# A change to a kernel

A Trainium2 kernel in raw Bass. Each change is traced through the code before it is run; then its result is given, and at the end why.

## The inputs

From the reference program:

~~~python
D_MODEL = 1024
BATCH = 1
SEQ = 256
DEPTH = 1
RET_HEADS = 8
RET_DK = 64
RET_DV = 128
RET_CHUNK = 128
ROPE_BASE = 10000.0
SB_HEADS = 8
SB_DH = 64
SB_BLOCK = 128
PEER_HEADS = 8
N_KEYS = 128
N_EXPERTS = N_KEYS * N_KEYS
PEER_TOPK = 16
PEER_DKEY = 256
PEER_CHUNK = 128
EPS = 1e-6
RET_QK = RET_HEADS * RET_DK
RET_V = RET_HEADS * RET_DV
SB_W = SB_HEADS * SB_DH
IN_SIZES = (RET_QK, RET_QK, RET_V, RET_V, SB_W, SB_W, SB_W, D_MODEL, D_MODEL)
IN_WIDTH = sum(IN_SIZES)
D_MIX = D_MODEL
ATTN_HEADS = 8
ATTN_HD = 64
ATTN_W = ATTN_HEADS * ATTN_HD
MOBA_BLOCK = 256
MOBA_TOPK = 3
Q_BLOCK = 128
REC_HEADS = 4
REC_DK = 128
REC_DV = 128
REC_W = REC_HEADS * REC_DK
REC_VW = REC_HEADS * REC_DV
REC_CHUNK = 64
PEER_NKEYS = 128
PEER_N = PEER_NKEYS * PEER_NKEYS
PEER_TOKEN_BLOCK = 128
NORM_EPS = 1e-6
IN_WIDTHS = [ATTN_W, ATTN_W, ATTN_W, REC_W, REC_W, REC_VW, REC_VW]
IN_COLS = sum(IN_WIDTHS)
IN_SPLITS = [int(c) for c in np.cumsum(IN_WIDTHS)[:-1]]
def setup_inputs(seed=0):
    out = dict(first_inputs(seed))
    for name, value in second_inputs(seed + 1).items():
        if name != "x":
            out[name + "_2"] = value
    return out
def setup_inputs(seed=0):
    import zlib
    import numpy as np
    out = dict(_drawn_inputs(seed))
    spreads = {}
    factors = {'ret_q_norm': 3.087,
     'ret_k_norm': 3.537,
     'ret_group_norm': 3.331,
     'sb_q_norm': 4.626,
     'sb_k_norm': 4.966,
     'rec_norm_g_2': 3.239,
     'norm2_g_2': 5.721}
    for name, (base, spread) in spreads.items():
        noise = np.random.default_rng([zlib.crc32(name.encode()), seed]).standard_normal(out[name].shape)
        drawn = base * np.exp(spread * noise) if base else spread * noise
        out[name] = __import__('jax').numpy.asarray(drawn.astype(out[name].dtype))
    for name, factor in factors.items():
        out[name] = (out[name] * factor).astype(out[name].dtype)
    return out
~~~

## The kernel

This version passes the check below. Parts that the changes do not touch are left out, as marked.

~~~python
from contextlib import ExitStack
import numpy as np
import concourse.bass as bass
from concourse import mybir
P = 128
F32 = mybir.dt.float32
F16 = mybir.dt.float16
F32R = mybir.dt.float32r
U32 = mybir.dt.uint32
ALU = mybir.AluOpType
ACT = mybir.ActivationFunctionType
AX = mybir.AxisListType
D = 1024
S = 256
TT = S // P
KC = D // P
EPS = 1e-6
HEADS = 8
HD = 64
RDV = 128
# ... lines 21 to 28 left out
IN1 = [("rq", 0, 512), ("rk", 512, 512), ("rv", 1024, 1024), ("sq", 3072, 512), ("sk", 3584, 512),
       ("sv", 4096, 512), ("rg", 2048, 1024), ("gb", 5632, 1024), ("ga", 4608, 1024)]
# ... lines 31 to 68 left out
NORM_GROUPS = (((0, 2),), ((0, 2),), ((0, 2),), ((0, 2),), ((0, 1), (1, 2)))
TURN_BANK = ((0, 1, 2, 3), (0, 1, 2, 3), (6, 7, 0, 2), (0, 1, 2, 3))
SCALE_BANK = (6, 7, 3, 7)
RAW_AT = 22528
# ... lines 73 to 80 stand in the diff
    for s in range(len(IN1_SLOTS)):
        if s == len(IN1_SLOTS) - 1:
            steps.append(("sb_split", 0))
        steps.append(("proj", s))
        for i in range(4):
            if s == HEADNORM[i]:
                steps.append(("headnorm", i))
            if s == HEADNORM[i] + (4 if i < 2 else 3):
# ... lines 89 to 108 stand in the diff
def schedule2():
    steps = []
    for s in range(len(IN2_SLOTS)):
        def pairs(late):
            return [h for h in range(PAIRS) if SCORES_AT[h] + late == s]
        level = s - LEVEL_AT[0] if s in LEVEL_AT else None
        if s == LEVEL_AT[-1] + 1:
            steps.append(("rec_level", 8))
        for h in pairs(1):
            steps.append(("m_norm", h))
        if level is not None:
            steps.append(("rec_factors", level + 1))
        if s == len(IN2_SLOTS) - 1:
            steps.append(("rec_norm", 0))
            steps.append(("proj_half", s))
            for h in pairs(2):
                steps.append(("m_values", h))
        steps.append(("proj", s))
        if s == 1:
            steps.append(("rec_prep", 0))
        if s == 2:
            steps.append(("rec_sums", 0))
        if s == 3:
            steps.append(("rec_decay", 1))
        if s < len(IN2_SLOTS) - 1:
            for h in pairs(2):
                steps.append(("m_values", h))
        if level is not None:
            steps.append(("rec_level", level))
            steps.append(("rec_take", level))
        if s == 12:
            steps.append(("rec_values", 0))
        for h in pairs(1):
            steps.append(("m_turn", h))
        for h in pairs(0):
            steps.append(("m_scores", h))
        if level is not None and level + 2 <= 8:
            steps.append(("rec_decay", level + 2))
    steps.append(("rec_gate", 0))
    return steps
def block_program(nc, weights, const1, const2, gains, keys_in, x, out):
    with ExitStack() as ctx:
        def sb(name, shape, dt=F32):
            return ctx.enter_context(nc.sbuf_tensor(name, shape, dt))
        def over_at(name, base, at, shape, dt=F32):
            return nc.alloc_sbuf_tensor_at(name, shape, dt, offset=offset_of[base] + at)
        def sem(name):
            return ctx.enter_context(nc.semaphore(name))
# ... lines 157 to 175 left out
        ps = ctx.enter_context(nc.psum_tensor("ps", [P, 8, 512], F32))
# ... lines 177 to 183 left out
        scale = scale_row.rearrange("p (t c) -> p t c", t=TT)
# ... lines 185 to 205 left out
        at = 0
        xs, at = carve(at, TT, D)
        raw1 = {}
        for n, _, w in IN1:
            raw1[n], at = carve(at, TT, w)
        tmpA, at = carve(at, TT, 512)
        tmpB_at = at
        tmpB, at = carve(at, TT, 512)
        headsT1 = {}
# ... lines 215 to 217 left out
        c1, at = carve(at, const1.shape[1])
        retm, at = carve(at, 2, 384)
        rety, _ = carve(TT * D, TT, HEADS, RDV)
        sbt_at = at
        sbt, at = carve(at, 2, 6, 384)
        keys1, at = carve(at, 2, NKEY)
# ... lines 224 to 226 left out
        sbT, _ = carve(start + 4 * TT * 512, HEADS // 2, S)
# ... lines 228 to 241 left out
        dmask = col(HEADS * 384).rearrange("p (h c) -> p h c", h=HEADS)
        tri = col(P)
        ones = col(P)
# ... lines 245 to 249 left out
        at = TT * D
# ... lines 251 to 256 left out
        c2, at = carve(at, const2.shape[1])
        ml, at = carve(at, 2, 384)
        mpT, at = carve(at, 2, 384)
        cum, at = carve(at, REC_H, TT, P)
        kk, at = carve(at, REC_H, TT, P)
        dlt, at = carve(at, REC_H, TT, P)
        qL, at = carve(at, REC_H, TT, P)
        kL, at = carve(at, REC_H, TT, P)
        qL2, _ = carve(0, REC_H, TT, P)
        kL2, _ = carve(REC_H * S, REC_H, TT, P)
        Ssum, at = carve(at, TT, REC_H, P)
        Sx, at = carve(at, REC_H, P)
        ry, at = carve(at, TT, REC_H, P)
        rt, at = carve(at, TT, REC_H, P)
# ... lines 271 to 316 left out
        dve_step = sem("dve_step")
# ... lines 318 to 339 left out
        hTc = sem("head_transposed_copied")
        rs_ready = sem("ret_scores_ready")
        rm_ready = sem("ret_masked_ready")
        rv_ready = sem("ret_values_ready")
        rv_copied = sem("ret_values_copied")
# ... lines 345 to 351 left out
        z_ready = sem("sb_scores_ready")
        ln_ready = sem("sb_log_ready")
        stay_ready = sem("sb_stay_ready")
        later_ready = sem("sb_later_ready")
        arg_ready = sem("sb_arg_ready")
        wexp_ready = sem("sb_exp_ready")
        w_ready = sem("sb_weights_ready")
        so_ready = sem("sb_out_ready")
        so_copied = sem("sb_out_copied")
# ... lines 361 to 395 left out
        for b in (1, 2):
            peer.append({n: sem(f"peer{b}_{n}") for n in (
# ... lines 398 to 403 left out
        def part(k, u):
            w = D // NORM_PARTS[k]
            return slice(u * w, (u + 1) * w)
        def bank(i, a=0, b=512):
            return ps[:, i, a:b]
# ... lines 409 to 419 stand in the diff
            def load(k, j):
                sp.dma_start(ring[:, j, :], weights[k * RING + j]).then_inc(slot_in[j], 16)
            def load_x(half):
                c = slice(half * 512, (half + 1) * 512)
# ... lines 424 to 449 left out
        def _(pool):
            def lows(first, end, places):
                with pool.Fori(first, end) as k:
                    for j in places:
                        pool.wait_ge(hi_ready[j], k + 1)
                        pool.tensor_tensor(wlo[:, j, :], ring[:, j, :], whi[:, j, :].bitcast(F32), ALU.subtract)\
                            .then_inc(lo_ready[j], 1)
            for j in range(2):
                pool.wait_ge(hi_ready[j], 1)
                pool.tensor_tensor(wlo[:, j, 512:], ring[:, j, 512:], whi[:, j, 512:].bitcast(F32), ALU.subtract)\
                    .then_inc(lo_ready[j], 1)
            for j in range(2, RING):
                pool.wait_ge(hi_ready[j], 1)
                pool.tensor_tensor(wlo[:, j, :], ring[:, j, :], whi[:, j, :].bitcast(F32), ALU.subtract)\
# ... lines 464 to 477 left out
        def _(pe):
# ... lines 479 to 602 left out
            def rows(h):
                return slice(HD * (h % 2), HD * (h % 2) + HD)
# ... lines 605 to 607 left out
                turns(2, 3)
            def out_unit(lhs, i, u, free, **how):
                def last_turned():
# ... lines 611 to 616 stand in the diff
                        if i == 0:
                            first_unit()
                        elif i < FIRST_GATE:
                            natural(H, HALVES * i, i, (proj_copied, i - 1) if i >= 2 else None)
                        else:
                            columns(H, HALVES * i, i, (proj_copied, i - 1) if i < FIRST_GATE + 2 else (gate_scaled, i - 1 - FIRST_GATE))
                    elif what == "scale":
                        pe.wait_ge(hready, 2)
                        scale_turns(0)
                    elif what == "headT":
                        name = ("rq", "rk", "sq", "sk")[i]
                        pe.wait_ge(hready, i + 1)
                        for r in range(2):
                            if i:
                                pe.wait_ge(hTc, 2 * i + r - 1)
# ... lines 632 to 638 stand in the diff
                        if i == 0:
# ... lines 640 to 690 stand in the diff
                    columns((sbhi, sblo), FIRST["sb"] + u, u, (gate_scaled, gates - 1 + u) if u < 2 else (ya_used, u - 1),
# ... lines 692 to 698 stand in the diff
                for u in range(4):
                    out_unit((mhi, mlo), 0, u, (o_used, u - 1) if u >= 2 else (ya_used, 7 + u),
                             left=None if u else (high_at(mix_hi, 0), left_at(LEFT["mix"])))
            base2 = FIRST_GATE
            def unit_taken(i):
                return col_copied if IN2_COLUMNS[i] else proj_copied, IN2_DONE[i] + (0 if IN2_COLUMNS[i] else base2)
            def pair_values(i):
# ... lines 706 to 709 left out
                for k, at, q in ((0, slice(0, S), slice(0, S)), (1, slice(S, S + P), slice(P, S))):
                    for h in range(2):
                        c = (2 * i + h) * HD
                        mm = pe.matmul(ps[rows(h), 1, q], raw2["va"][:, k, c:c + HD], mpT[:, h, at], start=k == 0, stop=k == 1,
                                       skip_group_check=True)
                mm.then_inc(m_out, 1)
            def attention2():
                for what, i in schedule2():
# ... lines 718 to 727 left out
                    elif what == "m_scores":
# ... lines 729 to 732 left out
                        for t in range(TT):
                            for h in range(2):
                                q, kT = colT["qa"][rows(h), i, :], colT["ka"][rows(h), i, :]
                                if t == 0:
                                    mm = pe.matmul(bank(PAIR_BANK + h, 0, P), q[:, 0:P], kT[:, 0:P], start=True, stop=True)
                                else:
                                    mm = pe.matmul(bank(PAIR_BANK + h, P, P + S), q[:, P:S], kT, start=True, stop=True)
# ... lines 740 to 804 left out
            def experts(b, keys):
# ... lines 806 to 826 left out
                for h in range(1, HEADS + 1):
# ... lines 828 to 835 left out
                    if h:
# ... lines 837 to 842 left out
                        for t in range(TT):
                            for c in range(2):
                                kT = keys[:, c if b == 0 else 2 * g + c, :]
# ... lines 846 to 860 left out
                def low_beside_tile(j, b):
                    for kc in range(KC):
                        c = slice(kc * P, (kc + 1) * P)
                        pe.matmul(bank(b), whi[:, j, c], hboth[:, :, kc, :], start=kc == 0, stop=False, skip_group_check=True)
                        mm = pe.matmul(bank(b, 0, S), wlo[:, j, c], hhi[:, kc, :], start=False, stop=kc == KC - 1,
                                       skip_group_check=True)
# ... lines 867 to 986 left out
        def _(eng):
            steps = [0]
            def settle(ins):
                steps[0] += 1
                ins.then_inc(act_step, 1)
                eng.wait_ge(act_step, steps[0])
# ... lines 993 to 1008 left out
            def highs_to(end):
                for m in range(split[0], end):
# ... lines 1011 to 1013 left out
                    eng.activation(whi[:, m % RING, :], ring[:, m % RING, :], ACT.Copy).then_inc(hi_ready[m % RING], 1)
                split[0] = end
            def turned(k):
                for b in range(4):
                    eng.wait_ge(ret_gated, 4 * k + b + 1)
                    eng.activation(hhi[:, 2 * b:2 * b + 2, :], bank(b).rearrange("p (j c) -> p j c", j=2), ACT.Copy)\
# ... lines 1020 to 1032 left out
            def rows(h):
                return slice(HD * (h % 2), HD * (h % 2) + HD)
# ... lines 1035 to 1038 left out
            def attention1():
                for what, i in schedule1():
                    if what == "proj":
# ... lines 1042 to 1047 left out
                        if name in squares1:
                            for t in range(TT):
                                eng.activation(squares1[name][:, t, off:off + SC], out[:, t, :], ACT.Square, scale=token_scale(t))\
                                   .then_inc(hsq, 1)
                        if i < FIRST_GATE:
                            eng.activation(raw1[name][:, 0, off:off + SC], out[:, 0, :], ACT.Copy, scale=token_scale(0))
                            eng.activation(raw1[name][:, 1, off:off + SC], out[:, 1, :], ACT.Copy, scale=token_scale(1))\
# ... lines 1055 to 1059 left out
                    elif what == "headnorm":
                        eng.wait_ge(hsum, i + 1)
                        eng.activation(stat[:, 7, :], stat[:, 5, :], ACT.Sqrt, bias=eps[:, 0:1], scale=1.0 / HD).then_inc(hstd, 1)
                    elif what == "headT":
                        name = ("rq", "rk", "sq", "sk")[i]
# ... lines 1065 to 1075 stand in the diff
                    elif what == "ret_norm" and i == 4:
                        eng.wait_ge(rg_var, 1)
# ... lines 1078 to 1096 stand in the diff
                highs_to(FIRST["sb"] + 2 + RING)
                turned(0)
                highs_to(FIRST["ret"] + RING)
                for b in range(4):
                    highs_to(FIRST["ret"] + HALVES * (b + 1) + RING)
                    eng.wait_ge(mix_ready, b + 1)
                    eng.activation(mhi[:, 2 * b:2 * b + 2, :], bank(b).rearrange("p (j c) -> p j c", j=2), ACT.Copy).then_inc(mix_hi, 1)
                residual_squares(0)
            def attention2():
                base = FIRST_GATE
                for what, i in schedule2():
                    if what == "proj_half":
                        highs_to(FIRST["in2"] + HALVES * i + 1 + RING)
                    elif what == "proj":
                        name, off = IN2_SLOTS[i]
                        if IN2_COLUMNS[i]:
# ... lines 1113 to 1117 left out
                            if name == "fr":
# ... lines 1119 to 1121 left out
                                for h in (2 * i, 2 * i + 1):
                                    f = colT["fr"][:, h, :]
                                    eng.activation(f, f, ACT.Identity, bias=lbs[:, 6, h:h + 1], scale=lbs[:, 7, h:h + 1])\
                                       .then_inc(fr_bound, 1)
                        else:
                            eng.wait_ge(slot_used, FIRST["in2"] + HALVES * (i + 1))
                            out, func = bank(4 + i % 2).rearrange("p (t c) -> p t c", t=2), FUNC.get(name, ACT.Copy)
                            eng.activation(raw2[name][:, 0, off:off + SC], out[:, 0, :], func, scale=token_scale(0))
                            eng.activation(raw2[name][:, 1, off:off + SC], out[:, 1, :], func, scale=token_scale(1))\
                               .then_inc(proj_copied, 1)
                            highs_to(FIRST["in2"] + HALVES * (i + 1) + RING)
                    elif what == "m_scores":
                        eng.wait_ge(m_max, i + 1)
                        for h in range(2):
                            for t in range(TT):
                                c = slice(0, P) if t == 0 else slice(P, P + S)
                                eng.activation(ml[:, h, c], ml[:, h, c], ACT.Exp, bias=mstat(h, 0, t),
                                               accum_out=mstat(h, 1, t)).then_inc(m_exp, 1)
                    elif what == "m_norm":
                        eng.wait_ge(m_rec, i + 1)
                        for h in range(2):
                            for t in range(TT):
                                c = slice(0, P) if t == 0 else slice(P, P + S)
                                eng.activation(ml[:, h, c], ml[:, h, c], ACT.Copy, scale=mstat(h, 2, t)).then_inc(m_prob, 1)
                    elif what == "m_turn":
# ... lines 1147 to 1149 left out
                        eng.activation(mpT, ps[:, 0:2, 0:384], ACT.Copy).then_inc(m_Tc, 1)
                    elif what == "m_values":
                        eng.wait_ge(m_out, i + 1)
                        eng.activation(chi[:, i, :], bank(1, 0, S), ACT.Copy).then_inc(c_hi, 1)
                    elif what == "rec_prep":
                        eng.wait_ge(fr_bound, REC_H)
                        eng.activation(dlt.rearrange("p h t c -> p (h t c)"), colT["fr"].rearrange("p h c -> p (h c)"),
                                       ACT.Ln).then_inc(g_log, 1)
                    elif what == "rec_decay":
                        eng.wait_ge(g_dlt, i)
                        if i < 8:
                            v, h = level(dlt, i)
                            eng.activation(v[:, :, h:], v[:, :, h:], ACT.Exp)
                            eng.activation(v[:, :, 0:h], v[:, :, 0:h], ACT.Exp, scale=-1.0).then_inc(g_exp, 1)
                        else:
                            eng.activation(dlt[:, :, 0, :], dlt[:, :, 0, :], ACT.Exp, scale=-1.0)
                            eng.activation(dlt[:, :, 1, :], cum[:, :, 1, :], ACT.Exp).then_inc(g_exp, 1)
                    elif what == "rec_level" and i == 8:
                        eng.wait_ge(g_s, TT * 8 + 1)
                        eng.activation(Sx.rearrange("p h c -> p (h c)"), bank(6), ACT.Copy).then_inc(g_sx, 1)
# ... lines 1170 to 1179 left out
                for b in range(2):
                    eng.wait_ge(t_ready, 4 + b + 1)
                    eng.activation(chi[:, 4 + 2 * b:6 + 2 * b, :], bank(6 + b).rearrange("p (j c) -> p j c", j=2),
                                   ACT.Copy).then_inc(t_copied, 1)
                highs_to(FIRST["out2"] + RING)
                residual_squares(1)
            def experts(b):
                n = peer[b]
                first_q, first_u, first_v = FIRST[f"q{b + 1}"], FIRST[f"u{b + 1}"], FIRST[f"v{b + 1}"]
                def high(m, j, k=0):
                    eng.wait_ge(slot_in[j], k * 16 + 16 * (m // RING + 1))
                    eng.wait_ge(slot_used, k * RING + (m - RING + 1))
                    eng.activation(whi[:, j, :], ring[:, j, :], ACT.Copy).then_inc(hi_ready[j], 1)
# ... lines 1193 to 1222 left out
                def take_low(k, j):
                    b = BESIDE_BANK[j // 2]
                    eng.activation(act[:, bass.ds(k * RING + j, 2), :], ps[:, b:b + 2, S:2 * S], ACT.Copy).then_inc(n["u_low"], 1)
# ... lines 1226 to 1241 left out
                def left(p, j):
                    eng.activation(shi[:, j, :, :], act[:, bass.ds(p * 2, 2), :], ACT.Copy).then_inc(n["shi_ready"], 1)
# ... lines 1244 to 1248 left out
                eng.activation(esel[:, :, 2, :, :].rearrange("p t h k -> p t (h k)"),
                               esel[:, :, 2, :, :].rearrange("p t h k -> p t (h k)"), ACT.Exp).then_inc(n["exp_ready"], 1)
# ... lines 1251 to 1283 left out
                if b == 0:
# ... lines 1285 to 1289 left out
                    eng.activation(lbs[:, 4:6, :], lbs[:, 2:4, :], ACT.Exp).then_inc(g_lbe, 1)
# ... lines 1291 to 1296 left out
            def first_right_half(j):
                eng.wait_ge(slot_in[j], 16)
                eng.activation(whi[:, j, 512:], ring[:, j, 512:], ACT.Copy).then_inc(hi_ready[j], 1)
# ... lines 1300 to 1344 left out
        def _(eng):
            steps = [0]
            def tick(ins):
                steps[0] += 1
                ins.then_inc(dve_step, 1)
            def settle(ins):
                tick(ins)
                eng.wait_ge(dve_step, steps[0])
# ... lines 1353 to 1356 left out
            def sums(k, g):
# ... lines 1358 to 1361 left out
                eng.tensor_scalar(stat[:, 1, a:b], stat[:, 1, a:b], 1.0 / D, EPS, ALU.mult, ALU.add).then_inc(nvar, 1)
# ... lines 1363 to 1366 left out
            def raw_low(k, b, lo, hi):
                eng.wait_ge(n_hi, KC * k + 2 * b + 2)
                for c in (2 * b, 2 * b + 1):
                    j = c % 2
                    last = eng.scalar_tensor_tensor(lo[:, c, :], bank(TURN_BANK[k][b], j * S, (j + 1) * S), gcol[:, k, c:c + 1],
                                                    hi[:, c, :].bitcast(F32), ALU.mult, ALU.subtract)
                last.then_inc(left_ready, 1)
            def scale_rows(k):
                eng.wait_ge(nrec, NORM_AT[k] + 1)
                eng.tensor_copy(scale, stat[:, 3, 0:TT].unsqueeze(2).to_broadcast([P, TT, P])).then_inc(nscale, 1)
            def take_scale(k):
                eng.wait_ge(nR, k + 1)
                settle(eng.tensor_copy(scale_row, bank(SCALE_BANK[k], 0, S)))
# ... lines 1380 to 1386 left out
            def normed_lows(i):
                for b in range(4):
                    c = slice(2 * b, 2 * b + 2)
                    eng.wait_ge(xh_ready, 4 * i + b + 1)
                    eng.tensor_tensor(hlo[:, c, :], turned(b), hhi[:, c, :].bitcast(F32), ALU.subtract).then_inc(xl_ready, 1)
            def rest(b, src, hi=hhi, lo=hlo):
                c = slice(2 * b, 2 * b + 2)
                eng.tensor_tensor(lo[:, c, :], src, hi[:, c, :].bitcast(F32), ALU.subtract).then_inc(left_ready, 1)
            def rows(h):
                return slice(HD * (h % 2), HD * (h % 2) + HD)
            def turned(i):
                return bank(i).rearrange("p (j c) -> p j c", j=2)
            def over(ap, n):
                return ap.unsqueeze(2).to_broadcast([P, ap.shape[1], n])
            def attention1():
                eng.wait_ge(left_ready, LEFT["in1"] + 4)
                for k in range(2):
                    tick(eng.tensor_tensor(rope_gain[:, k], rope[:, :, 2 * k:2 * k + 2, :],
                                           hgain[:, k:k + 1, :].unsqueeze(2).to_broadcast([P, TT, 2, HD]), ALU.mult))
                tick(eng.tensor_scalar(head_gain[:, 0], hgain[:, 2, :], HD ** -0.5, None, ALU.mult))
                tick(eng.tensor_copy(head_gain[:, 1], hgain[:, 3, :]))
# ... lines 1408 to 1411 left out
                R = scale_row.unsqueeze(1).to_broadcast([P, 2, S])
                for what, i in schedule1():
# ... lines 1414 to 1416 left out
                        eng.tensor_tensor(gateT[name][:, off // P:off // P + 2, :], bank(4 + i % 2).rearrange("p (j t) -> p j t", j=2),
                                          R, ALU.mult).then_inc(gate_scaled, 1)
                        if i in DVE_SPLITS:
                            high_copy(HALVES * i + 1 + RING)
# ... lines 1421 to 1427 stand in the diff
                        high_copy(HALVES * i + 1 + RING)
                    elif what == "headnorm":
                        name = ("rq", "rk", "sq", "sk")[i]
                        X = tiles(raw1[name])
# ... lines 1432 to 1434 left out
                        eng.tensor_reduce(stat[:, 5, :], tiles(squares1[name]), AX.X, ALU.add).then_inc(hsum, 1)
                        eng.wait_ge(hstd, i + 1)
                        settle(eng.reciprocal(head_scale, stat[:, 7, :]))
                        eng.wait_ge(proj_copied, HEADNORM[i] + 1)
                        settle(eng.tensor_tensor(X, X, over(head_scale, HD), ALU.mult))
                        if i < 2:
                            X4, A4 = (v.rearrange("p (t h) c -> p t h c", t=TT) for v in (X, tiles(tmpA)))
                            cs, sn = (rope_gain[:, i, :, k:k + 1, :].to_broadcast([P, TT, HEADS, HD]) for k in range(2))
                            for t in range(TT):
                                tick(eng.tensor_tensor(turned_sin[t], X4[:, t], sn[:, t], ALU.mult))
                            settle(eng.tensor_tensor(A4, X4, cs, ALU.mult))
                            H2 = HD // 2
                            for t in range(TT):
                                x, a, s = X4[:, t], A4[:, t], turned_sin[t]
                                tick(eng.tensor_tensor(x[:, :, 0:H2], a[:, :, 0:H2], s[:, :, H2:HD], ALU.subtract))
                                last = eng.tensor_tensor(x[:, :, H2:HD], a[:, :, H2:HD], s[:, :, 0:H2], ALU.add)
                                if t == 0:
                                    tick(last)
                        else:
                            last = eng.tensor_tensor(X, X, head_gain[:, i - 2:i - 1, :].to_broadcast([P, 16, HD]), ALU.mult)
# ... lines 1455 to 1468 stand in the diff
                            eng.wait_ge(dve_step, steps[0])
                            tick(eng.tensor_tensor(Y, Y, over(stat[:, 5, :], RDV), ALU.subtract))
                        elif i == 2:
                            eng.wait_ge(dve_step, steps[0])
                            tick(eng.tensor_tensor(A, Y, Y, ALU.mult))
                        elif i == 3:
                            eng.wait_ge(dve_step, steps[0])
                            settle(eng.tensor_reduce(stat[:, 4, :], A, AX.X, ALU.add))
                            eng.tensor_scalar(stat[:, 5, :], stat[:, 4, :], 1.0 / RDV, EPS, ALU.mult, ALU.add)\
                               .then_inc(rg_var, 1)
                        elif i == 5:
                            eng.wait_ge(rg_std, 1)
# ... lines 1481 to 1505 stand in the diff
                    for c in (2 * b, 2 * b + 1):
                        x = bank(b, c % 2 * S, (c % 2 + 1) * S)
                        last = eng.scalar_tensor_tensor(x, x, ret_gain[:, c:c + 1], gateT["rg"][:, c, :], ALU.mult, ALU.mult)
                    last.then_inc(ret_gated, 1)
# ... lines 1510 to 1532 left out
                for u in range(4):
                    c = slice(2 * u, 2 * u + 2)
# ... lines 1535 to 1537 left out
                    eng.tensor_tensor(turned(u), turned(u), mixed[:, c, :], ALU.add).then_inc(mix_ready, 1)
# ... lines 1539 to 1542 left out
            def residual(i):
                k = 2 * i + 1
                for u in range(4):
                    if u:
                        raw_low(k, u - 1, rlo, rhi)
                    c = slice(u * SC, (u + 1) * SC)
                    eng.wait_ge(slot_used, FIRST[f"out{i + 1}"] + HALVES * (u + 1))
                    eng.tensor_tensor(xres[:, :, c], xres[:, :, c], bank(4 + u % 2).rearrange("p (t c) -> p t c", t=TT),
                                      ALU.add).then_inc(o_used, 1)
# ... lines 1552 to 1557 left out
            def attention2():
                base = FIRST_GATE
                R = scale_row.unsqueeze(1).to_broadcast([P, 2, S])
                for what, i in schedule2():
# ... lines 1562 to 1568 left out
                    elif what == "m_values":
                        eng.wait_ge(c_hi, i + 1)
                        eng.tensor_tensor(clo[:, i, :], bank(1, 0, S), chi[:, i, :].bitcast(F32), ALU.subtract).then_inc(m_outc, 1)
# ... lines 1572 to 1582 left out
                    elif what == "rec_prep":
                        f = colT["fr"]
                        eng.wait_ge(fr_bound, REC_H)
                        eng.tensor_scalar(kk.rearrange("p h t c -> p (h t c)"), f.rearrange("p h c -> p (h c)"), -1.0, 1.0,
                                          ALU.mult, ALU.add).then_inc(g_f, 1)
# ... lines 1588 to 1625 left out
                    elif what == "rec_values":
                        eng.wait_ge(g_sq, TT)
                        eng.tensor_reduce(stat[:, 5, 0:8], rt.rearrange("p t h c -> p (t h) c"), AX.X, ALU.add).then_inc(g_sum, 1)
# ... lines 1629 to 1660 left out
            def experts(b):
# ... lines 1662 to 1711 left out
                eng.tensor_tensor(bank(5, S, 2 * S), bank(5, 0, S), ghi, ALU.subtract).then_inc(n["rows_ready"], 1)
# ... lines 1713 to 1727 left out
                def add_low(k, q):
# ... lines 1729 to 1731 left out
                    eng.tensor_tensor(a, ps[:, b:b + 2, 0:S], a, ALU.add).then_inc(n["u_added"], 1)
# ... lines 1733 to 1775 left out
                if b == 0:
# ... lines 1777 to 1780 left out
                    eng.tensor_tensor(lbs[:, 3, :], lbl[:, 1, :], lbs[:, 0, :], ALU.subtract).then_inc(g_lbm, 1)
# ... lines 1782 to 1787 left out
                    eng.tensor_scalar(lbs[:, 7, :], lbs[:, 6, :], -1.0, 1.0, ALU.mult, ALU.add).then_inc(g_lb, 1)
# ... lines 1789 to 1843 left out
def shape_constants():
# ... lines 1845 to 1860 left out
    tri = (np.arange(P)[:, None] > np.arange(P)[None, :]).astype(f)
# ... lines 1862 to 1920 left out
~~~

## The check

Each version is built for the chip and then run in the instruction-level simulator with its race detector on. The run must end, and the outputs must be finite and agree with the reference within bounds. A version can fail by a data race, a semaphore race, a deadlock, NaN or inf, wrong values, a read of memory that it has not written, or a refusal by the build. The simulator fills memory that was never written with NaN and refuses most reads of bytes that still belong to an earlier tile.

## Change 1, to the kernel above

~~~diff
--- before.py
+++ after.py
@@ -73,8 +73,11 @@
 NORM_AT = [sum(len(g) for g in NORM_GROUPS[:k]) for k in range(5)]
 ACT_SQUARES = (2, 4, 4, 4, 4)
 SQUARES_AT = [sum(ACT_SQUARES[:k]) for k in range(5)]
+PAIRS = HEADS // 2
 HEADNORM = (1, 3, 9, 11)
 DVE_SPLITS = range(14, 23)
+RET_SCORES_AT = (8, 10, 12, 14)
+SB_SCORES_AT = (15, 17, 19, 21)
 RET_NORM_AT = (17, 18, 19, 20, 23, 24)
 def schedule1():
     steps = []
@@ -89,20 +92,19 @@
                 steps.append(("headT", i))
         if s == 8:
             steps.append(("scale", 0))
-        if 8 <= s < 8 + HEADS:
-            steps.append(("ret_scores", s - 8))
-        if 9 <= s < 9 + HEADS:
-            steps.append(("ret_values", s - 9))
-        if 15 <= s < 15 + HEADS:
-            steps.append(("sb_scores", s - 15))
-        if 16 <= s < 16 + HEADS:
-            steps.append(("sb_later", s - 16))
-        if 17 <= s < 17 + HEADS:
-            steps.append(("sb_values", s - 17))
+        if s in RET_SCORES_AT:
+            steps.append(("ret_scores", RET_SCORES_AT.index(s)))
+        if s - 1 in RET_SCORES_AT:
+            steps.append(("ret_values", RET_SCORES_AT.index(s - 1)))
+        if s - 2 in SB_SCORES_AT:
+            steps.append(("sb_values", SB_SCORES_AT.index(s - 2)))
+        if s in SB_SCORES_AT:
+            steps.append(("sb_scores", SB_SCORES_AT.index(s)))
+        if s - 1 in SB_SCORES_AT:
+            steps.append(("sb_later", SB_SCORES_AT.index(s - 1)))
         if s in RET_NORM_AT:
             steps.append(("ret_norm", RET_NORM_AT.index(s)))
     return steps
-PAIRS = HEADS // 2
 SCORES_AT = (6, 7, 9, 11)
 PAIR_BANK = 2
 LEVEL_AT = (4, 5, 6, 7, 8, 9, 10, 11)
@@ -409,11 +411,15 @@
         def row(w, at):
             return ps[:, 4 + w // 2, bass.ds((w % 2) * S + at, TOK)]
         rope_gain = bank(0).rearrange("p (i t k c) -> p i t k c", i=2, t=TT, k=2)
-        head_gain = bank(2, 0, 2 * HD).rearrange("p (i c) -> p i c", i=2)
-        head_scale = bank(2, 2 * HD, 2 * HD + 16)
+        head_gain = bank(1, 0, 2 * HD).rearrange("p (i c) -> p i c", i=2)
+        head_scale = bank(1, 2 * HD, 2 * HD + 16)
         turned_sin = [bank(i).rearrange("p (h c) -> p h c", c=HD) for i in (3, 6)]
         strict_ps = bank(7, 0, 384)
-        Z_BANK = (0, 3)
+        def head_bank(i, r):
+            return (2 if i < 2 else 0) if r else 7
+        strict_pair = strict_ps.unsqueeze(1).to_broadcast([P, 2, 384])
+        Z_BANK = (2, 3)
+        z_pair = ps[:, 2:4, 0:384]
         LEFT = {"in1": 0, "ret": 4, "mix": 8, "q1": 12, "in2": 16, "cat": 20, "q2": 22}
         @block.sync
         def _(sp):
@@ -611,6 +617,15 @@
                     pe.wait_ge(o_used, 4 * i + u)
                     turns(2 * i + 1, u - 1)
                 natural(lhs, FIRST[f"out{i + 1}"] + HALVES * u, u, free, between=last_turned if u else None, **how)
+            def pair_scores(query, key, i):
+                for k in range(TT):
+                    for h in range(2):
+                        q, kT = headsT1[query][rows(h), i, :], headsT1[key][rows(h), i, :]
+                        if k == 0:
+                            mm = pe.matmul(bank(Z_BANK[h], 0, S), kT[:, 0:P], q, start=True, stop=True)
+                        else:
+                            mm = pe.matmul(bank(Z_BANK[h], S, S + P), kT[:, P:S], q[:, P:S], start=True, stop=True)
+                return mm
             def attention1():
                 for what, i in schedule1():
                     if what == "proj":
@@ -632,7 +647,7 @@
                             for j in range(2):
                                 for t in range(TT):
                                     c = (2 * r + j) * P
-                                    mm = pe.transpose(bank((7, 1)[r], j * S + t * P, j * S + (t + 1) * P),
+                                    mm = pe.transpose(bank(head_bank(i, r), j * S + t * P, j * S + (t + 1) * P),
                                                       raw1[name][:, t, c:c + P], ident[:, :])
                             mm.then_inc(hTr, 1)
                     elif what == "ret_scores":
@@ -640,51 +655,51 @@
                             pe.wait_ge(hTc, 4)
                         else:
                             pe.wait_ge(rm_ready, i)
-                        q, kT = headsT1["rq"][rows(i), i // 2, :], headsT1["rk"][rows(i), i // 2, :]
-                        pe.matmul(bank(3, 0, S), kT[:, 0:P], q, start=True, stop=True)
-                        pe.matmul(bank(3, S, S + P), kT[:, P:S], q[:, P:S], start=True, stop=True).then_inc(rs_ready, 1)
+                        pair_scores("rq", "rk", i).then_inc(rs_ready, 1)
                     elif what == "ret_values":
                         pe.wait_ge(rm_ready, i + 1)
                         if i == 0:
                             pe.wait_ge(proj_copied, 8)
                         else:
                             pe.wait_ge(rv_copied, i)
-                        m, v = retm[:, i % 2, :], raw1["rv"][:, :, i * RDV:(i + 1) * RDV]
-                        pe.matmul(bank(6, 0, P), m[:, 0:P], v[:, 0, :], start=True, stop=True)
-                        pe.matmul(bank(6, P, 2 * P), m[:, P:S], v[:, 0, :], start=True, stop=False)
-                        pe.matmul(bank(6, P, 2 * P), m[:, S:S + P], v[:, 1, :], start=False, stop=True)\
-                          .then_inc(rv_ready, 1)
+                        for h in range(2):
+                            m, v = retm[:, h, :], raw1["rv"][:, :, (2 * i + h) * RDV:(2 * i + h + 1) * RDV]
+                            o = h * S
+                            pe.matmul(bank(6, o, o + P), m[:, 0:P], v[:, 0, :], start=True, stop=True)
+                            pe.matmul(bank(6, o + P, o + 2 * P), m[:, P:S], v[:, 0, :], start=True, stop=False)
+                            mm = pe.matmul(bank(6, o + P, o + 2 * P), m[:, S:S + P], v[:, 1, :], start=False, stop=True)
+                        mm.then_inc(rv_ready, 1)
                     elif what == "sb_scores":
                         if i == 0:
                             pe.wait_ge(hTc, 8)
-                        elif i >= 2:
-                            pe.wait_ge(stay_ready, i - 1)
-                        q, kT = headsT1["sq"][rows(i), i // 2, :], headsT1["sk"][rows(i), i // 2, :]
-                        z = Z_BANK[i % 2]
-                        pe.matmul(bank(z, 0, S), kT[:, 0:P], q, start=True, stop=True)
-                        pe.matmul(bank(z, S, S + P), kT[:, P:S], q[:, P:S], start=True, stop=True).then_inc(z_ready, 1)
+                        else:
+                            pe.wait_ge(stay_ready, i)
+                        pair_scores("sq", "sk", i).then_inc(z_ready, 1)
                     elif what == "sb_later":
                         pe.wait_ge(stay_ready, i + 1)
                         if i:
                             pe.wait_ge(arg_ready, i)
                         else:
                             pe.wait_ge(const_in, N_CONST)
-                        ls = sbt[:, i % 2, 0, :]
-                        pe.matmul(bank(1, 0, S), tri, ls[:, 0:S], start=True, stop=False, skip_group_check=True)
-                        pe.matmul(bank(1, P, S), ones, ls[:, S:S + P], start=False, stop=True, skip_group_check=True)
-                        pe.matmul(bank(1, S, S + P), tri, ls[:, S:S + P], start=True, stop=True,
-                                  skip_group_check=True).then_inc(later_ready, 1)
+                        for h in range(2):
+                            ls = sbt[:, h, 0, :]
+                            pe.matmul(bank(h, 0, S), tri, ls[:, 0:S], start=True, stop=False, skip_group_check=True)
+                            pe.matmul(bank(h, P, S), ones, ls[:, S:S + P], start=False, stop=True, skip_group_check=True)
+                            mm = pe.matmul(bank(h, S, S + P), tri, ls[:, S:S + P], start=True, stop=True, skip_group_check=True)
+                        mm.then_inc(later_ready, 1)
                     elif what == "sb_values":
                         pe.wait_ge(w_ready, i + 1)
                         if i == 0:
                             pe.wait_ge(proj_copied, 14)
-                        if i >= 2:
-                            pe.wait_ge(so_copied, i - 1)
-                        w, v = sbt[:, i % 2, 5, :], raw1["sv"][:, :, i * HD:(i + 1) * HD]
-                        pe.matmul(ps[rows(i), 2, 0:S], v[:, 0, :], w[:, 0:S], start=True, stop=False,
-                                  skip_group_check=True)
-                        pe.matmul(ps[rows(i), 2, P:S], v[:, 1, :], w[:, S:S + P], start=False, stop=True,
-                                  skip_group_check=True).then_inc(so_ready, 1)
+                            pe.wait_ge(rv_copied, PAIRS)
+                        else:
+                            pe.wait_ge(so_copied, i)
+                        for k, at, q in ((0, slice(0, S), slice(0, S)), (1, slice(S, S + P), slice(P, S))):
+                            for h in range(2):
+                                c = (2 * i + h) * HD
+                                mm = pe.matmul(ps[rows(h), 6, q], raw1["sv"][:, k, c:c + HD], sbt[:, h, 5, at], start=k == 0,
+                                               stop=k == 1, skip_group_check=True)
+                        mm.then_inc(so_ready, 1)
                 pe.wait_ge(sb_left, 1)
                 gates = len(IN1_SLOTS) - FIRST_GATE
                 for u in range(4):
@@ -692,7 +707,7 @@
                             parts=(0,), halves=1)
                     if u == 1:
                         pe.wait_ge(rg_ready, 1)
-                        pe.wait_ge(so_copied, HEADS)
+                        pe.wait_ge(so_copied, PAIRS)
                         turn16(lambda t, c: rety[:, t, c, :], 0)
                 for u in range(4):
                     columns(H, FIRST["ret"] + HALVES * u, u, (ya_used, u + 3), left=None if u else (high_at(t_copied, 0), left_at(LEFT["ret"])))
@@ -1065,11 +1080,11 @@
                         for r in range(2):
                             eng.wait_ge(hTr, 2 * i + r + 1)
                             eng.activation(headsT1[name][:, 2 * r:2 * r + 2, :],
-                                           bank((7, 1)[r]).rearrange("p (j c) -> p j c", j=2), ACT.Copy).then_inc(hTc, 1)
+                                           bank(head_bank(i, r)).rearrange("p (j c) -> p j c", j=2), ACT.Copy).then_inc(hTc, 1)
                     elif what == "ret_values":
                         eng.wait_ge(rv_ready, i + 1)
-                        eng.activation(rety[:, :, i, :], bank(6, 0, S).rearrange("p (t c) -> p t c", t=TT), ACT.Copy)\
-                           .then_inc(rv_copied, 1)
+                        eng.activation(rety[:, :, 2 * i:2 * i + 2, :].rearrange("p t h c -> p h t c"),
+                                       bank(6).rearrange("p (h t c) -> p h t c", h=2, t=TT), ACT.Copy).then_inc(rv_copied, 1)
                     elif what == "ret_norm" and i == 5:
                         eng.wait_ge(gate_scaled, 4)
                         eng.activation(gateT["rg"], gateT["rg"], ACT.Silu).then_inc(rg_opened, 1)
@@ -1078,19 +1093,17 @@
                         eng.activation(stat[:, 4, :], stat[:, 5, :], ACT.Sqrt).then_inc(rg_std, 1)
                     elif what == "sb_scores":
                         eng.wait_ge(z_ready, i + 1)
-                        if i >= 2:
-                            eng.wait_ge(w_ready, i - 1)
-                        b = sbt[:, i % 2, :, :]
-                        settle(eng.activation(b[:, 2, :], bank(Z_BANK[i % 2], 0, 384), ACT.Abs))
-                        settle(eng.activation(b[:, 3, :], b[:, 2, :], ACT.Exp, scale=-1.0))
-                        eng.activation(b[:, 4, :], b[:, 3, :], ACT.Ln, bias=1.0).then_inc(ln_ready, 1)
+                        if i:
+                            eng.wait_ge(w_ready, i)
+                        settle(eng.activation(sbt[:, :, 2, :], z_pair, ACT.Abs))
+                        settle(eng.activation(sbt[:, :, 3, :], sbt[:, :, 2, :], ACT.Exp, scale=-1.0))
+                        eng.activation(sbt[:, :, 4, :], sbt[:, :, 3, :], ACT.Ln, bias=1.0).then_inc(ln_ready, 1)
                     elif what == "sb_later":
                         eng.wait_ge(arg_ready, i + 1)
-                        b = sbt[:, i % 2, :, :]
-                        eng.activation(b[:, 3, :], b[:, 2, :], ACT.Exp).then_inc(wexp_ready, 1)
+                        eng.activation(sbt[:, :, 3, :], sbt[:, :, 2, :], ACT.Exp).then_inc(wexp_ready, 1)
                     elif what == "sb_values":
                         eng.wait_ge(so_ready, i + 1)
-                        eng.activation(sbT[rows(i), i // 2, :], ps[rows(i), 2, 0:S], ACT.Copy).then_inc(so_copied, 1)
+                        eng.activation(sbT[:, i, :], bank(6, 0, S), ACT.Copy).then_inc(so_copied, 1)
                     elif what == "sb_split":
                         open_gate("gb", 8, gb_opened)
                 open_gate("ga", 12, ga_opened)
@@ -1421,7 +1434,7 @@
                     elif what == "scale":
                         take_scale(0)
                     elif what == "sb_split":
-                        eng.wait_ge(so_copied, HEADS)
+                        eng.wait_ge(so_copied, PAIRS)
                         settle(eng.tensor_copy(sbhi[:, :, :], sbT))
                         eng.tensor_tensor(sblo[:, :, :], sbT, sbhi[:, :, :].bitcast(F32), ALU.subtract).then_inc(sb_left, 1)
                     elif what == "proj" and i in DVE_SPLITS:
@@ -1455,14 +1468,14 @@
                         last.then_inc(hready, 1)
                     elif what == "ret_scores":
                         eng.wait_ge(rs_ready, i + 1)
-                        if i >= 2:
-                            eng.wait_ge(rv_ready, i - 1)
-                        eng.tensor_tensor(retm[:, i % 2, :], bank(3, 0, 384), dmask[:, i, :], ALU.mult).then_inc(rm_ready, 1)
+                        if i:
+                            eng.wait_ge(rv_ready, i)
+                        eng.tensor_tensor(retm, z_pair, dmask[:, 2 * i:2 * i + 2, :], ALU.mult).then_inc(rm_ready, 1)
                     elif what == "ret_norm":
                         Y = rety.rearrange("p t h c -> p (t h) c")
                         A = xs.rearrange("p t (h c) -> p (t h) c", c=RDV)
                         if i == 0:
-                            eng.wait_ge(rv_copied, HEADS)
+                            eng.wait_ge(rv_copied, PAIRS)
                             settle(eng.tensor_reduce(stat[:, 4, :], Y, AX.X, ALU.add))
                             tick(eng.tensor_scalar(stat[:, 5, :], stat[:, 4, :], 1.0 / RDV, None, ALU.mult))
                         elif i == 1:
@@ -1481,25 +1494,22 @@
                             settle(eng.reciprocal(stat[:, 5, :], stat[:, 4, :]))
                             eng.tensor_tensor(Y, Y, over(stat[:, 5, :], RDV), ALU.mult).then_inc(rg_ready, 1)
                     elif what == "sb_scores":
-                        b = sbt[:, i % 2, :, :]
-                        z = bank(Z_BANK[i % 2], 0, 384)
                         if i == 0:
                             eng.wait_ge(hTc, 8)
                             tick(eng.tensor_copy(strict_ps, strict))
                         eng.wait_ge(ln_ready, i + 1)
                         eng.wait_ge(dve_step, steps[0])
-                        settle(eng.scalar_tensor_tensor(b[:, 0, :], z, 0.0, b[:, 4, :], ALU.max, ALU.add))
-                        tick(eng.scalar_tensor_tensor(b[:, 1, :], z, 0.0, b[:, 4, :], ALU.min, ALU.subtract))
-                        eng.tensor_tensor(b[:, 0, :], b[:, 0, :], strict_ps, ALU.mult).then_inc(stay_ready, 1)
+                        settle(eng.scalar_tensor_tensor(sbt[:, :, 0, :], z_pair, 0.0, sbt[:, :, 4, :], ALU.max, ALU.add))
+                        tick(eng.scalar_tensor_tensor(sbt[:, :, 1, :], z_pair, 0.0, sbt[:, :, 4, :], ALU.min, ALU.subtract))
+                        eng.tensor_tensor(sbt[:, :, 0, :], sbt[:, :, 0, :], strict_pair, ALU.mult).then_inc(stay_ready, 1)
                     elif what == "sb_later":
-                        b = sbt[:, i % 2, :, :]
                         eng.wait_ge(later_ready, i + 1)
                         eng.wait_ge(dve_step, steps[0])
-                        eng.tensor_tensor(b[:, 2, :], b[:, 1, :], bank(1, 0, 384), ALU.subtract).then_inc(arg_ready, 1)
-                        if i >= 2:
-                            eng.wait_ge(so_ready, i - 1)
+                        eng.tensor_tensor(sbt[:, :, 2, :], sbt[:, :, 1, :], ps[:, 0:2, 0:384], ALU.subtract).then_inc(arg_ready, 1)
+                        if i:
+                            eng.wait_ge(so_ready, i)
                         eng.wait_ge(wexp_ready, i + 1)
-                        eng.tensor_tensor(b[:, 5, :], b[:, 3, :], strict_ps, ALU.mult).then_inc(w_ready, 1)
+                        eng.tensor_tensor(sbt[:, :, 5, :], sbt[:, :, 3, :], strict_pair, ALU.mult).then_inc(w_ready, 1)
                 eng.wait_ge(gb_opened, 1)
                 def gated(b):
                     eng.wait_ge(t_ready, b + 1)
~~~

### Trace

1. The diff, hunk by hunk.
 - Schedule: adds `RET_SCORES_AT` and `SB_SCORES_AT`, moves `PAIRS` up, and replaces eight per-head steps per stage by four per-pair steps. `sb_values` now precedes `sb_scores`.
 - PSUM map: `head_gain` and `head_scale` move from bank 2 to bank 1. `head_bank` gives 7, 2 or 0. `Z_BANK` is (2, 3), with `z_pair` and `strict_pair`.
 - PE: `pair_scores`; headT banks; `ret_values` fills all of bank 6; `sb_later` uses banks 0 and 1; `sb_values` moves from bank 2 to bank 6; one final wait becomes `PAIRS`.
 - ACT: headT source, `rety` copy of two heads, `sbt[:, :, k, :]` operands, `sbT[:, i, :]`.
 - DVE: `so_copied` and `rv_copied` waits to `PAIRS`; paired `retm` and `sbt` operations.

2. Schedule by hand. The slots are rq 2, rk 2, rv 4, sq 2, sk 2, sv 2, rg 4, gb 4, ga 4, so s runs 0..25. headT falls at 5, 7, 12, 14. Ret scores fall at 8, 10, 12, 14 and values at 9, 11, 13, 15. Sb scores fall at 15, 17, 19, 21, later at 16, 18, 20, 22, values at 17, 19, 21, 23. `sb_split` at 25 follows the last value step. `ret_norm` 0 at 17 follows `ret_values` 3 at 15. `PAIRS` is 4 and is defined before every use.

3. Does bank 1 suit `head_gain`? DVE writes it after `wait_ge(left_ready, LEFT["in1"] + 4)`, when all four `raw_low` reads, each behind `n_hi`, are through. PE's headT formerly used bank 1 for r=1 and now uses 2 or 0. Headnorm 2 and 3 read bank 1 at s=9 and 11. The next printed PE writer is `sb_later` 0 at s=16, behind `hTc` 8, hence headT 3, hence `hready` 4. The body of `first_unit` is left out.

4. Is bank 2 or bank 0 live when headT writes it? At s=5 bank 2 held only the turned x, consumed before `hready` 1. At s=7, r=1 waits `hTc` 2, which is ACT's copy of headT 0's second half. At s=12 bank 0 held `rope_gain`, last read in headnorm 1, before `hready` 2; PE waits `hready` 3. Headnorm 3 may overlap headT 2, but DVE is then in bank 1 and PE in 7 and 0. At s=14, r=1 waits `hTc` 6.

5. Ret scores. Trip 0 waits `hTc` 4, so bank 2 is drained; bank 3 held `turned_sin`, finished at `hready` 2. Trip 1 waits `rm_ready` 1, and trip 3 waits `rm_ready` 3. Each DVE trip reads both banks in one instruction and increments once. Head 2i+h sits at `rows(h)`, index i, equal to the old `rows(i), i // 2`.
 Could the two row tiles collide? The Trainium skill's PSUM page says that different row tiles may not write one bank at once. Here h=0 always writes bank 2 and h=1 always bank 3, so no bank sees both tiles. The second `start=True` in each bank comes after a finished group.

6. `retm` is `carve(at, 2, 384)`, the shape of `z_pair` and of `dmask[:, 2 * i:2 * i + 2, :]`. Only one input is in PSUM. Overwriting it needs the previous pair's matmuls done: `if i: eng.wait_ge(rv_ready, i)`. At i=3 that is 3, from s=13. There is no cycle, since PE `ret_values` 2 needs `rm_ready` 3 from s=12 and `rv_copied` 2.

7. Bank 6 in `ret_values`: o is 0 or 256, and the last column is 512, exactly one bank. Head 1's first matmul clears bits for the whole bank; is head 0 still accumulating? Its group ended with `stop=True` just before, and TensorE matmuls complete in program order. Scale transposes in bank 6 were taken by `take_scale(0)` with a settle, before `rm_ready` 1. Later trips wait `rv_copied` i.
 ACT reads `(h t c)` = 2·2·128 and writes `rety` permuted to h, t, c; layouts agree. `rety` begins at 2048 floats and covers raw rq and rk, whose transposes ended at `hTc` 4.

8. Sb scores. At s=15 PE has already passed `rm_ready` 4 in `ret_values` 3, so banks 2 and 3 are free. `hTc` 8 covers the sq and sk heads. Trip 1 waits `stay_ready` 1; DVE's last z read precedes that increment on its in-order queue, and ACT's Abs precedes `ln_ready`. Trip 3 waits `stay_ready` 3.

9. `sbt` is now reused every pair rather than every second head, so each slot needs a distance-one guard.
 - Slots 2, 3, 4 (ACT): `w_ready` i, after DVE's read of 3; slot 2's reader is ACT's own Exp before `wexp_ready`, and slot 4's readers precede `stay_ready`.
 - Slot 0 (DVE): PE's read ended at `later_ready` i, waited in the previous `sb_later`.
 - Slot 1: its reader signalled `arg_ready`, which ACT needed before `wexp_ready`, which DVE waited for.
 - Slot 5: `if i: eng.wait_ge(so_ready, i)`.
 The same-engine chain Abs, Exp, Ln is settled. The first DVE result in slot 0 is settled before the strict multiply.

10. Strict mask: `strict_ps` is written to bank 7 after `hTc` 8, then `wait_ge(dve_step, steps[0])`. `strict_pair` repeats it with step 0 over two heads. The operations pair it with SBUF slots only. `z_pair` is paired with slot 4 in SBUF, so no instruction has two PSUM tensors.

11. `sb_later`: banks 0 and 1, first use after `hTc` 8; from trip 1 on, `arg_ready` i marks both read. Inside each bank the full-width group ends at `ones` before the third matmul's `start=True`.

12. `sb_values`: trip 0 waits `w_ready` 1, `proj_copied` 14 (slots 0..13 done, sv included) and `rv_copied` 4, the added line that frees bank 6. Trips 1..3 wait `so_copied` i. For k=0 both heads open a group in bank 6. Does head 1's start clear head 0's bits? The zero region is bank × written quadrants; head 0 writes partitions 0-63, head 1 64-127, so they are separate. Both contract over 128 rows, so these are column tiles, not row tiles. ACT reads all partitions at `so_ready` i+1.

13. Deadlock check at s=17: PE runs `sb_values` 0 (needs `w_ready` 1 from s=16), then `sb_scores` 1. ACT waits `so_ready` 1, then `z_ready` 2 and `w_ready` 1. DVE's `sb_later` 0 at s=16 needs from the other engines only `later_ready` 1 and `wexp_ready` 1. At s=23 `sb_values` 3 needs `w_ready` 4 from s=22. No cycle appears, and printed totals of 4 match `PAIRS`.

14. Tail: PE waits `sb_left`, which follows `so_copied` 4 and all DVE work of the loop steps through s=24, so `turn16` finds the lower banks idle. `ret_norm` pieces keep their `dve_step` waits. Unseen waits on the recounted semaphores in left-out lines cannot be checked.

15. Weighing: no printed fault found. The riskiest new access is `sb_values` in bank 6, closed by `pe.wait_ge(rv_copied, PAIRS)` at first and `pe.wait_ge(so_copied, i)` after. The single-buffered `sbt` is next, closed by `w_ready` i and `so_ready` i. The forecast is a pass, with small risk left in unseen counts or overlays.

Verdict before the run: it passes the check (chance of passing: 88 in 100).

### Result

The version passed the check. It also gave the right result on a Trainium2 chip.

## Why change 1 passed

A near version failed with a data race:

~~~text
PsumBankConflict: PSUM bank conflict (core 0): PE WRITE(ps) and the earlier DVE READ(ps) both use PSUM bank 0, partitions 0-31, and nothing orders them: the earlier instruction is DVE instruction #39 and engine PE is only synchronized with DVE instructions through #33.
Prior Instruction I-8359 : DVE TensorTensor out=[dt.float32@act_set+15360:[[32768, 128], [1, 1024]]] in=[dt.float32@act_set+3072:[[32768, 128], [1, 1024]], dt.float32@ps_set+256:[[4096, 128], [128, 2], [0, 8], [1, 64]]] op=AluOpType.mult  update:S[dve_step]++1
[cut]
~~~

From that version to this one:

~~~diff
--- before.py
+++ after.py
@@ -416,4 +416,6 @@
         turned_sin = [bank(i).rearrange("p (h c) -> p h c", c=HD) for i in (3, 6)]
         strict_ps = bank(7, 0, 384)
+        def head_bank(i, r):
+            return (2 if i < 2 else 0) if r else 7
         strict_pair = strict_ps.unsqueeze(1).to_broadcast([P, 2, 384])
         Z_BANK = (2, 3)
@@ -646,5 +648,5 @@
                                 for t in range(TT):
                                     c = (2 * r + j) * P
-                                    mm = pe.transpose(bank((7, 0)[r], j * S + t * P, j * S + (t + 1) * P),
+                                    mm = pe.transpose(bank(head_bank(i, r), j * S + t * P, j * S + (t + 1) * P),
                                                       raw1[name][:, t, c:c + P], ident[:, :])
                             mm.then_inc(hTr, 1)
@@ -1079,5 +1081,5 @@
                             eng.wait_ge(hTr, 2 * i + r + 1)
                             eng.activation(headsT1[name][:, 2 * r:2 * r + 2, :],
-                                           bank((7, 0)[r]).rearrange("p (j c) -> p j c", j=2), ACT.Copy).then_inc(hTc, 1)
+                                           bank(head_bank(i, r)).rearrange("p (j c) -> p j c", j=2), ACT.Copy).then_inc(hTc, 1)
                     elif what == "ret_values":
                         eng.wait_ge(rv_ready, i + 1)
~~~

The easiest place to break was `headT` 0, at s=5. PE waits there only for `hready` 1, while DVE may still be in headnorm 1 (s=3), which ends with `hready` 2. Headnorm 1 reads `rope_gain` in bank 0, uses `head_scale` in bank 1, and keeps `turned_sin` in banks 3 and 6.

The near version sent r=1 to `bank((7, 0)[r])`. The message names a DVE multiply reading `ps_set+256` with steps 128, 0, 1. In elements that is `rope_gain` at i=1, k=0, and `act_set+3072` is raw `rk`: the `settle(eng.tensor_tensor(A4, X4, cs, ALU.mult))` of headnorm 1. PE was synchronized only through DVE #33, likely the end of headnorm 0. The PE instruction is cut from the message; likely it is `headT` 0 at r=1.

`return (2 if i < 2 else 0) if r else 7` sends that write to bank 2, free because `head_gain` and `head_scale` now stand in bank 1. Bank 0 is used only from `headT` 2, after `hready` 3. The kernel before the change used bank 1 for r=1, with the gains in bank 2.

The deciding rule is in the message and the PSUM skill page: two engines on one bank and quadrant must be ordered. The version passed on the simulator and on the chip.

The trace in hindsight. The forecast was right. Step 4 decided it: it placed `rope_gain` in bank 0 until `hready` 2 and showed bank 0 written only after `hready` 3, with bank 2 used at s=5. It did not say that headnorm 1 can overlap `headT` 0, which is the very race of the near version, and step 15 named `sb_values` in bank 6 as riskiest instead.

Step 3 lists headnorm 2 and 3 in bank 1; headnorm 0 and 1 also use `head_scale` there, which changes nothing.

Step 3 rested partly on the left-out `first_unit`, and step 14 on the left-out body of `turn16`. The clean runs settle the doubt of steps 14 and 15 about unseen waits and overlays for this version.

To carry over. When a change moves scratch tensors or transpose outputs among PSUM banks, take each PE write's wait value and list which banks the other engine's next step, not yet covered by that wait, still reads or writes.
